# A change to a kernel

A Trainium2 kernel in raw Bass. Each change is traced through the code before it is run; then its result is given, and at the end why.

## The inputs

From the reference program:

~~~python
D_MODEL = 1024
BATCH = 1
SEQ = 2048
DEPTH = 1
DEC_BATCH = 8
DEC_SEQ = 16
PAST_LEN = 4096
CHUNK = 64
POOL_WINDOWS = (2, 4, 8, 16)
POOL_PAST = max(POOL_WINDOWS) - 1
POOL_WIDTH = D_MODEL // 4
POOL_GROUP = POOL_WIDTH // len(POOL_WINDOWS)
CONV_WIDTH = 3 * D_MODEL // 8
CONV_K = 31
SCONV_WIDTH = D_MODEL - POOL_WIDTH - CONV_WIDTH
SCONV_K = 3
MIX_WIDTH = POOL_WIDTH + CONV_WIDTH + SCONV_WIDTH
IN_WIDTH = POOL_WIDTH + 2 * CONV_WIDTH + 3 * SCONV_WIDTH
D_FF = -(-8 * D_MODEL // (3 * 256)) * 256
EPS = 1e-6
kernel_name = 'hybrid_pool_conv_streaming_step'
_drawn_inputs = setup_inputs
def setup_inputs(seed: int = 0) -> dict:
    key = jax.random.key(seed)
    ks = jax.random.split(key, 25)
    f32 = jnp.float32
    def nrm(k, shape, s):
        return jax.random.normal(k, shape, f32) * s
    D = D_MODEL
    return {
        'x_prompt': nrm(ks[0], (BATCH, SEQ, D), 1.0),
        'x_sample': nrm(ks[1], (DEC_BATCH, DEC_SEQ, D), 1.0),
        'c_prompt': nrm(ks[2], (BATCH, D), 1.0),
        'c_sample': nrm(ks[3], (DEC_BATCH, D), 1.0),
        'state_pool': nrm(ks[4], (DEPTH, DEC_BATCH, POOL_PAST, POOL_WIDTH), 1.0),
        'state_conv': nrm(ks[5], (DEPTH, DEC_BATCH, CONV_K - 1, CONV_WIDTH), 0.5),
        'state_sconv': nrm(ks[6], (DEPTH, DEC_BATCH, SCONV_K - 1, SCONV_WIDTH), 1.0),
        'w_ada': nrm(ks[7], (DEPTH, D, 6 * D), 0.5 * D ** -0.5),
        'b_ada': nrm(ks[8], (DEPTH, 6 * D), 0.02),
        'g_pre_mix': 1.0 + nrm(ks[9], (DEPTH, D), 0.05),
        'g_post_mix': 1.0 + nrm(ks[10], (DEPTH, D), 0.05),
        'g_pre_ffn': 1.0 + nrm(ks[11], (DEPTH, D), 0.05),
        'g_post_ffn': 1.0 + nrm(ks[12], (DEPTH, D), 0.05),
        'w_in': nrm(ks[13], (DEPTH, D, IN_WIDTH), D ** -0.5),
        'w_pool': nrm(ks[14], (DEPTH, len(POOL_WINDOWS), POOL_GROUP, POOL_GROUP), POOL_GROUP ** -0.5),
        's_pool': 1.0 + nrm(ks[15], (DEPTH, POOL_WIDTH), 0.05),
        'w_dw': nrm(ks[16], (DEPTH, CONV_K, CONV_WIDTH), CONV_K ** -0.5),
        'b_dw': nrm(ks[17], (DEPTH, CONV_WIDTH), 0.02),
        'ln_g': 1.0 + nrm(ks[18], (DEPTH, CONV_WIDTH), 0.05),
        'ln_b': nrm(ks[19], (DEPTH, CONV_WIDTH), 0.02),
        'w_sc': nrm(ks[20], (DEPTH, SCONV_K, SCONV_WIDTH), SCONV_K ** -0.5),
        'w_out': nrm(ks[21], (DEPTH, MIX_WIDTH, D), MIX_WIDTH ** -0.5),
        'w_gate': nrm(ks[22], (DEPTH, D, D_FF), D ** -0.5),
        'w_up': nrm(ks[23], (DEPTH, D, D_FF), D ** -0.5),
        'w_down': nrm(ks[24], (DEPTH, D_FF, D), D_FF ** -0.5),
    }
def setup_inputs(seed=0):
    import zlib
    import numpy as np
    out = dict(_drawn_inputs(seed))
    spreads = {}
    factors = {'g_post_mix': 3.474,
     'g_pre_ffn': 2.9,
     'g_post_ffn': 4.042,
     's_pool': 7.748,
     'b_dw': 8.0,
     'ln_g': 7.315,
     'ln_b': 37.401}
    for name, (base, spread) in spreads.items():
        noise = np.random.default_rng([zlib.crc32(name.encode()), seed]).standard_normal(out[name].shape)
        drawn = base * np.exp(spread * noise) if base else spread * noise
        out[name] = __import__('jax').numpy.asarray(drawn.astype(out[name].dtype))
    for name, factor in factors.items():
        out[name] = (out[name] * factor).astype(out[name].dtype)
    return out
~~~

## The kernel

This version passes the check below. Parts that the changes do not touch are left out, as marked.

~~~python
from contextlib import ExitStack
import concourse.bass as bass
from concourse import mybir
F32 = mybir.dt.float32
F32R = mybir.dt.float32r
BF16 = mybir.dt.bfloat16
ALU = mybir.AluOpType
ACT = mybir.ActivationFunctionType
P = 128
D = 1024
KD = D // P
T_SAMPLE, T_PROMPT = 128, 2048
SEQS, STEPS = 8, 16
TILES = (T_SAMPLE + T_PROMPT) // P
TB = 3
NB = -(-TILES // TB)
LAST_TB = TILES - TB * (NB - 1)
N = TB * P
EPS = 1e-6
ROWS = 1 + SEQS
MOD_K = 2 * ROWS + 1
# ... lines 22 to 25 left out
HIST, SHIST = TAPS - 1, STAPS - 1
# ... lines 27 to 34 stand in the diff
RING = 5
# ... lines 36 to 51 left out
SEQ = REST + T_GROUPS + POOL_GROUPS + ["mean"] + N_GROUPS + ["var"]
SEQ_LAST = REST + POOL_GROUPS + ["mean", "var"]
# ... lines 54 to 59 stand in the diff
NY1 = NPOOL + NSC
Y_ROW = {"g": 0, "a": NPOOL, "h": NPOOL + NCONV}
C_ID, C_EPS, C_NHALF = 0, P, P + TB
C_END = C_NHALF + TB
E_ONES, E_SELP, E_SELS, E_CNT = 0, P, 2 * P, 3 * P
# ... lines 65 to 72 stand in the diff
    def step(self, instruction):
        instruction.then_inc(self.sem, 1)
        self.n += 1
        return self.base + self.n
    def enter_loop(self):
        self.before, self.base, self.n = self.base + self.n, None, 0
# ... lines 79 to 83 left out
def is_first(b):
    return isinstance(b, int) and b == 0
def is_last(b):
    return isinstance(b, int) and b == NB - 1
def tiles_of(b):
    return LAST_TB if is_last(b) else TB
# ... lines 90 to 97 left out
def pos_in(b, j):
    return 3 * j if is_first(b) else j
def unit_in(b, j):
# ... lines 101 to 106 stand in the diff
    return isinstance(n, int) and n < UNITS0 and n % 3 == 2
# ... lines 108 to 114 left out
def build(nc, x_all, c_all, consts, consts_a, cols, gpost, b_ada, w_ada, w_mix, w_pool, w_gu, w_dn,
# ... lines 116 to 118 left out
    with ctx:
        def sb(name, shape, dt=F32, scope=ctx):
            return scope.enter_context(nc.sbuf_tensor(name, shape, dt))
        def sem(name):
            return ctx.enter_context(nc.semaphore(name))
        con = sb("con", [P, C_END])
        col = sb("col", [P, Q_END])
        shsc = sb("shsc", [P, 4, KD, ROWS])
        gate2 = sb("gate2", [P, D])
        gate2_first = sb("gate2_first", [P, D])
        raw = sb("raw", [P, RING, D])
        whi = sb("whi", [P, RING, D], F32R)
        wlo = sb("wlo", [P, RING, D], F32R)
# ... lines 132 to 134 left out
        xt = sb("xt", [P, TB, D])
        xr = sb("xr", [P, TB, D])
        junk = sb("junk", [P, D], BF16)
        ssq_x = sb("ssq_x", [P, TB])
        rstd_x = sb("rstd_x", [P, TB])
        ssq_m = sb("ssq_m", [P, TB])
        rstd_m = sb("rstd_m", [P, TB])
        ps = ctx.enter_context(nc.psum_tensor("ps", [P, 8, 512], F32))
# ... lines 143 to 165 left out
        x_landed = sem("x_landed")
        x_ssq = sem("x_ssq")
        pool_step = sem("pool_step")
        x_rstd = sem("x_rstd")
        xn_ready = sem("xn_ready")
# ... lines 171 to 173 left out
        work_full = sem("work_full")
        work_read = sem("work_read")
        act_step = sem("act_step")
# ... lines 177 to 190 left out
        mix_ssq = sem("mix_ssq")
        mix_rstd = sem("mix_rstd")
        res_landed = sem("res_landed")
        res_tiles = sem("res_tiles")
        stored = sem("stored")
        states_stored = sem("states_stored")
        gu_hi = sem("gu_hi")
        gate_lo = sem("gate_lo")
        up_lo = sem("up_lo")
        gu_used = sem("gu_used")
        dn_hi = sem("dn_hi")
        dn_lo = sem("dn_lo")
        dn_used = sem("dn_used")
# ... lines 204 to 209 left out
        gu_landed = [sem(f"gu_landed{i}") for i in range(4)]
        dn_landed = [sem(f"dn_landed{i}") for i in range(2)]
        x_v = x_all.rearrange("(n p) d -> p n d", p=P)
        x1_v = x1_all.rearrange("(n p) d -> p n d", p=P)
        y_v = y_all.rearrange("(n p) d -> p n d", p=P)
        def sequence(b):
            return SEQ_FIRST if is_first(b) else SEQ_LAST if is_last(b) else SEQ
# ... lines 217 to 230 left out
        def full_count(b, name):
            names = [x for x in NOT_PROJECTED if x in sequence(b)]
            return KD + len(NOT_PROJECTED) * b + (names.index(name) + 1)
        FULL_A = full_count(NB - 1, "var")
        A = ExitStack()
# ... lines 236 to 239 left out
        gate1 = sb("gate1", [P, D], scope=A)
        gate1_first = sb("gate1_first", [P, D], scope=A)
# ... lines 242 to 260 left out
        B = ExitStack()
        g_hi = sb("g_hi", [P, NF, N], F32R, scope=B)
        g_lo = sb("g_lo", [P, NF, N], F32R, scope=B)
        s_buf = sb("s_buf", [P, 2, N], scope=B)
        g_f = sb("g_f", [P, 2, N], scope=B)
        raw5 = sb("raw5", [P, D], scope=B)
# ... lines 267 to 275 stand in the diff
            return TB * (r - NB) + (TB + TILES + (t + 1 if t is not None else
                                             tiles_of(r - NB) if isinstance(r, int) else TB))
# ... lines 278 to 285 left out
        def mix_ps(t):
# ... lines 287 to 293 left out
        def norm_full(q, k):
            if isinstance(q, int) and q == 0:
                return k + 1
            if isinstance(q, int) and q < NB:
                return full_count(q - 1, f"t{k}")
            return FULL_A + KD * (q - NB) + k + 1
        def last_unit_in(s):
            return TOTAL - 1 - (TOTAL - 1 - s) % RING
        block = ctx.enter_context(nc.Block())
# ... lines 303 to 308 stand in the diff
                load_ada(n)
            sp.dma_start(con[:, :], consts).then_inc(const_landed, 16)
            sp.dma_start(con_a[:, :], consts_a).then_inc(const_landed, 16)
# ... lines 312 to 322 stand in the diff
                    last = n - RING
# ... lines 324 to 326 left out
                sp.dma_start(raw[:, s, :], src).then_inc(w_landed[s], 16)
            for j in range(NIN):
# ... lines 329 to 332 left out
                if j == 1:
                    for i in range(2):
                        sp.dma_start(xr[:, i, :], gpost[i:i + 1, :].to_broadcast([P, D])).then_inc(gpost_landed, 16)
# ... lines 336 to 339 left out
                    for c in range(NSC):
# ... lines 341 to 347 stand in the diff
            sp.wait_ge(w_pool_zeroed, 1)
# ... lines 349 to 352 left out
                load_w(1, j, w_mix[j])
# ... lines 354 to 374 stand in the diff
                sp.dma_start(x1_v[:, bass.ds(TB * b - TB, TB), :], xr[:, :, :]).then_inc(stored, 16)
# ... lines 376 to 390 left out
            for j in range(NSC):
# ... lines 392 to 398 stand in the diff
            sp.wait_ge(w_lo, lo_count(TOTAL - 1))
            def load_gu(b, m, par):
                sp.wait_ge(gate_lo, NF * b + m - 1)
                sp.dma_start(raw[:, 2 * par, :], w_gu[2 * m]).then_inc(gu_landed[2 * par], 16)
# ... lines 403 to 411 stand in the diff
                with sp.Fori(1, NF // 4 + 1) as i:
                    for par in range(2):
                        load_gu(b, 2 * i + par, par)
                sp.wait_ge(res_tiles, res_count(b + NB - 1, None))
                if isinstance(b, int) and b == 0:
                    sp.dma_start(x1_v[:, TB * (NB - 1):TILES, :], xr[:, 0:LAST_TB, :]).then_inc(stored, 16)
                    sp.wait_ge(states_stored, 16 * 2 * NMIX)
                    sp.wait_ge(w_used, TOTAL)
                else:
# ... lines 421 to 438 stand in the diff
            ffn_loads(0, TB)
# ... lines 440 to 443 left out
            sp.wait_ge(res_tiles, TB + 2 * TILES)
            sp.dma_start(y_v[:, TB * (NB - 1):TILES, :], xr[:, 0:LAST_TB, :]).then_inc(stored, 16)
            sp.wait_ge(stored, 16 * 2 * NB)
        @block.tensor
        def _(pe):
# ... lines 449 to 521 left out
            def token_major(a_hi, a_lo, b_hi, b_lo, k, nk, nt, left=None):
                for t in range(nt):
                    if left is not None:
                        pe.wait_ge(res_tiles, left + t + 1)
                    c = slice(t * P, (t + 1) * P)
                    for st, mv, first, end in ((a_hi, b_hi, k == 0, False), (a_hi, b_lo, False, False),
                                               (a_lo, b_hi, False, k == nk - 1)):
                        for h in range(2):
                            w = slice(512 * h, 512 * h + 512)
                            last = mm(ps[:, 2 + 2 * t + h, :], st[:, k, c], mv[:, w], first, end)
                return last
# ... lines 533 to 541 left out
            def stage_group(b, name, nt_next):
                nt = tiles_of(b)
                out = ps[:, bank_of(b, name), 0:nt * P]
                if name[0] == "t":
                    transposes(b + 1, int(name[1]), nt_next, bank_of(b, name), group(b, name) - (name != AGAIN))
                    return
                pe.wait_ge(work_read, group(b, name) - 1)
                if name == "mean":
                    pe.wait_ge(z_ready, NCONV * (b + 1))
                    for j in range(NCONV):
                        last = mm(out, ones, pslot("a", j)[:, 0:nt * P], j == 0, j == NCONV - 1)
                elif name == "var":
                    pe.wait_ge(zsq_ready, NCONV * (b + 1))
                    for j in range(NCONV):
                        last = mm(out, ones, zsq(j)[:, 0:nt * P], j == 0, j == NCONV - 1)
                else:
                    c = int(name[-1])
                    pe.wait_ge(pooled_ready, NPOOL * b + (c + 1))
                    last = mm(out, w_pl[:, c, :], pslot("g", c)[:, 0:nt * P], True, True)
                last.then_inc(work_full, 1)
            def mixer_block(b, nt_next):
# ... lines 563 to 567 left out
                if is_first(b):
# ... lines 569 to 579 left out
                    for name in POOL_GROUPS + ["mean", "var"]:
                        stage_group(b, name, nt_next)
# ... lines 582 to 594 stand in the diff
            with pe.Fori(1, NB - 2) as b:
# ... lines 596 to 615 left out
            def ffn_block(b, nt_next):
# ... lines 617 to 629 left out
                pe.wait_ge(res_tiles, res_count(b + NB - 1, None))
# ... lines 631 to 639 stand in the diff
            with pe.Fori(1, NB - 2) as b:
# ... lines 641 to 644 left out
        def _(act):
# ... lines 646 to 661 left out
            def split_unit(b, pos):
# ... lines 663 to 669 left out
                nc.scalar.activation(whi[:, s, :], raw[:, s, :], ACT.Copy).then_inc(w_hi, 1)
            LEAD = RING - 1
            def split_ahead(b, pos):
                n = pos + LEAD - stream_len(b)
                if n < 0:
# ... lines 675 to 699 stand in the diff
                    act.wait_ge(h_lo_ready, free)
# ... lines 701 to 703 left out
                nc.scalar.activation(h_f[:, k % 2, c:nt * P], ps[:, bank, c:nt * P], ACT.Identity,
                                     scale=shsc[:, 2 * ph + 1, k, 0:1], bias=shsc[:, 2 * ph, k, 0:1])\
                  .then_inc(work_read, 1)
            def h_split(k, nt, read):
# ... lines 708 to 714 stand in the diff
            x_normalise(0, TB)
# ... lines 716 to 723 left out
            def evacuate(b, j, at=None):
# ... lines 725 to 732 left out
                src = ps[:, bank_of(*(at or (b, j))), 0:nt * P]
# ... lines 734 to 756 left out
            def stage_group(b, name, nt_next):
# ... lines 758 to 770 left out
                elif name == "var":
# ... lines 772 to 777 left out
                    nc.scalar.activation(r, r, ACT.Exp, scale=-0.5).then_inc(seed_ready, 1)
                else:
                    c = int(name[-1])
                    nc.scalar.activation(pslot("g", c)[:, 0:nt * P], src, ACT.Copy,
                                         scale=col[:, Q_SP + c:Q_SP + c + 1]).then_inc(work_read, 1)
            def squares_of_centred(b):
                for j in range(NCONV):
                    w = slice(0, tiles_of(b) * P)
                    act.wait_ge(zc_ready, NCONV * b + (j + 1))
# ... lines 787 to 793 stand in the diff
                    act.wait_ge(zn_ready, NCONV * b + (j + 1))
                    nc.scalar.activation(pslot("a", j)[:, w], pslot("a", j)[:, w], ACT.Silu,
                                         scale=col[:, Q_LG + j:Q_LG + j + 1],
                                         bias=col[:, Q_LB + j:Q_LB + j + 1]).then_inc(yb_ready, 1)
                for i in range(NY1, NMIX):
                    y_split(b, i)
# ... lines 800 to 808 left out
            def mixer_block(b, nt_next):
                for j in range(ROT + 1, NIN):
                    if is_first(b):
                        ahead_first(j)
                    else:
# ... lines 814 to 820 stand in the diff
                    split_ahead(b + 1, j)
                    evacuate(b + 1, j, (b, f"n{j}") if j < ROT else None)
                if is_first(b):
# ... lines 824 to 832 left out
                    stage_group(b, "mean", nt_next)
# ... lines 834 to 860 stand in the diff
            own.enter_loop()
# ... lines 862 to 864 left out
            own.leave_loop(NB - 3, ACT_STEPS_A)
# ... lines 866 to 884 stand in the diff
                split()
                act.wait_ge(g_ready, NF * b + m + 1)
                nc.scalar.activation(g_hi[:, bass.ds(m, 1), 0:nt * P].rearrange("p a n -> p (a n)"),
                                     g_f[:, par, 0:nt * P], ACT.Copy).then_inc(g_hi_ready, 1)
            def ffn_block(b, nt_next):
                nt = tiles_of(b)
                mix_nt = LAST_TB if isinstance(b, int) and b == 0 else TB
                def split_two_on(m, par, i_times=None):
                    count = 16 * (NF // 2) * b + (i_times + 32 if i_times is not None else 16 * (m // 2) + 32)
                    act.wait_ge(gu_landed[2 * par], count)
                    nc.scalar.activation(whi[:, 2 * par, :], raw[:, 2 * par, :], ACT.Copy).then_inc(gu_hi, 1)
                    act.wait_ge(gu_used, 2 * NF * b + 2 * m + 2)
                    act.wait_ge(gu_landed[2 * par + 1], count)
                    nc.scalar.activation(whi[:, 2 * par + 1, :], raw[:, 2 * par + 1, :], ACT.Copy).then_inc(gu_hi, 1)
                with act.Fori(0, NF // 2 - 1) as i:
                    for par in range(2):
# ... lines 901 to 914 stand in the diff
                        act.wait_ge(work_full, FULL_A + KD * (b + 1) + (c + 1))
# ... lines 916 to 936 stand in the diff
            with act.Fori(1, NB - 2) as b:
                own.in_loop(b - 1, ACT_STEPS_B)
# ... lines 939 to 942 left out
        @block.gpsimd
# ... lines 944 to 954 stand in the diff
                nc.gpsimd.tensor_tensor(wlo[:, s, :], raw[:, s, :], whi[:, s, :].bitcast(F32), ALU.subtract)\
# ... lines 956 to 964 left out
            def h_rest(q, k, nt):
                pool.wait_ge(h_hi_ready, KD * q + (k + 1))
                nc.gpsimd.tensor_tensor(h_lo[:, k, 0:nt * P], h_f[:, k % 2, 0:nt * P],
                                        h_hi[:, k, 0:nt * P].bitcast(F32), ALU.subtract).then_inc(h_lo_ready, 1)
            def y_rest(b, i):
                w = slice(0, tiles_of(b) * P)
                pool.wait_ge(y_hi_ready, NMIX * b + (i + 1))
# ... lines 972 to 979 stand in the diff
# ... lines 980 to 984 left out
            def mixer_block(b, nt_next):
                for j in range(ROT + 1, NIN):
                    if is_first(b):
                        ahead_first(j)
# ... lines 989 to 996 stand in the diff
# ... lines 997 to 1001 left out
                    for i in range(1, 5):
                        y_rest(b, i)
                    lo_ahead(b + 1, 2)
# ... lines 1005 to 1020 stand in the diff
# ... lines 1021 to 1034 left out
            def lo_gate(b, m, par):
                pool.wait_ge(gu_hi, 2 * NF * b + 2 * m + 1)
                nc.gpsimd.tensor_tensor(wlo[:, 2 * par, :], raw[:, 2 * par, :], whi[:, 2 * par, :].bitcast(F32),
                                        ALU.subtract).then_inc(gate_lo, 1)
            def ffn_block(b, nt_next):
                with pool.Fori(1, NF // 2) as i:
# ... lines 1041 to 1056 stand in the diff
                steps.in_loop(b - 1, POOL_STEPS_B)
# ... lines 1058 to 1062 left out
        def _(dve):
# ... lines 1064 to 1067 left out
            tt = nc.vector.tensor_tensor
# ... lines 1069 to 1076 left out
            def columns(i, bank):
                dve.wait_ge(cols_full, i + 1)
                src = ps[:, bank, 0:2 * KD * MOD_K].rearrange("p (n m) -> p n m", m=MOD_K)
                dst = shsc[:, 2 * i:2 * i + 2, :, :].rearrange("p i k r -> p (i k) r")
# ... lines 1081 to 1120 left out
            def h_rest(q, k, nt):
                dve.wait_ge(h_hi_ready, KD * q + (k + 1))
                tt(h_lo[:, k, 0:nt * P], h_f[:, k % 2, 0:nt * P], h_hi[:, k, 0:nt * P].bitcast(F32), ALU.subtract)\
                    .then_inc(h_lo_ready, 1)
# ... lines 1125 to 1138 left out
            def mixers(b, nt_next):
# ... lines 1140 to 1272 left out
                dve.wait_ge(work_read, group(b, "mean") + 1)
# ... lines 1274 to 1281 stand in the diff
                after(own.step(tt(w, v, r, ALU.mult)))
                after(own.step(tt(w, w, r, ALU.mult)))
                after(own.step(nc.vector.tensor_scalar(w, w, -0.5, 1.5, ALU.mult, ALU.add)))
                after(own.step(tt(r, r, w, ALU.mult)))
                for j in range(NCONV):
                    z = pslot("a", j)[:, 0:nt * P]
                    tt(z, z, r, ALU.mult).then_inc(zn_ready, 1)
                if not is_last(b):
                    short_conv(b + 1, 0, lambda: None)
                w = slice(0, nt * P)
# ... lines 1292 to 1298 stand in the diff
            def keep_history(buf, j, n_hist, np_):
                own.step(nc.vector.tensor_copy(buf[:, j, 0:n_hist], buf[:, j, np_:np_ + n_hist]))
            def short_conv(b, j, between):
                nt, first = tiles_of(b), is_first(b)
# ... lines 1303 to 1328 left out
                tt(h[:, 0:nt * P], c[:, 0:nt * P], g[:, 0:nt * P], ALU.mult).then_inc(yc_ready, 1)
                between()
# ... lines 1331 to 1343 stand in the diff
                own.step(nc.vector.tensor_copy(gate_first[:, :], gate_[:, :]))
                for t in range(nt):
                    if t + 1 < nt:
                        ats.append(scaled(t + 1))
                    added(t, ats[t])
# ... lines 1349 to 1359 left out
            def lo_up(b, m, par):
                s = 2 * par + 1
                dve.wait_ge(gu_hi, 2 * NF * b + 2 * m + 2)
# ... lines 1363 to 1369 stand in the diff
                tt(g_f[:, par, 0:nt * P], ps[:, 2 * par + 1, 0:nt * P], s_buf[:, par, 0:nt * P], ALU.mult)\
# ... lines 1371 to 1377 left out
            def ffn_block(b, nt_next):
                nt = tiles_of(b)
                with dve.Fori(0, NF // 2 - 1) as i:
                    for par in range(2):
# ... lines 1382 to 1392 stand in the diff
                residual(NB + 1 + b, nt, gate2, gate2_first)
# ... lines 1394 to 1446 left out
    w_dn = np.asarray(w_down)[0].reshape(NF, P, D)
    wa = np.asarray(w_ada)[0].reshape(KD, P, 6, D).transpose(2, 0, 1, 3).reshape(6 * KD, P, D)
    def state_cols(a):
        bb, rows, ch = a.shape
# ... lines 1451 to 1473 left out
~~~

## The check

Each version is built for the chip and then run in the instruction-level simulator with its race detector on. The run must end, and the outputs must be finite and agree with the reference within bounds. A version can fail by a data race, a semaphore race, a deadlock, NaN or inf, wrong values, a read of memory that it has not written, or a refusal by the build. The simulator fills memory that was never written with NaN and refuses most reads of bytes that still belong to an earlier tile.

## Change 1, to the kernel above

~~~diff
--- before.py
+++ after.py
@@ -27,8 +27,8 @@
 NMIX = NPOOL + NCONV + NSC
 FF = 2816
 NF = FF // P
-ORDER = [("h", 0), ("c", 0), ("b", 0), ("a", 0), ("g", 0), ("h", 1), ("c", 1), ("b", 1),
-         ("a", 1), ("g", 1), ("a", 2), ("g", 2), ("h", 2), ("c", 2), ("b", 2), ("x", 0), ("x", 1)]
+ORDER = [("h", 0), ("c", 0), ("b", 0), ("a", 0), ("g", 0), ("a", 1), ("g", 1), ("h", 1), ("c", 1),
+         ("b", 1), ("a", 2), ("g", 2), ("h", 2), ("c", 2), ("b", 2), ("x", 0), ("x", 1)]
 NIN = len(ORDER)
 SLOT = {"a": 0, "g": 3, "h": 6, "c": 9, "b": 12}
 COL0 = {"x": 0, "a": 256, "g": 640, "h": 1024, "b": 1408, "c": 1792}
@@ -54,6 +54,7 @@
 AGAIN = "t3"
 STAGE_AFTER = {0: ["t0", "t1"], 1: ["t2"], 2: ["t3"], 3: ["t4"], 4: ["t5"], 5: ["t6", "t7"],
                6: ["pool0", "pool1"], 7: ["mean"]}
+STAGE_AFTER_LAST = {3: ["pool0", "pool1"], 4: ["mean"], 6: ["var"]}
 GROUPS = len(SEQ)
 NOT_PROJECTED = [x for x in SEQ if x not in REST + N_GROUPS]
 Y = [("h", 0), ("g", 0), ("g", 1), ("h", 1), ("h", 2), ("a", 0), ("a", 1), ("a", 2)]
@@ -65,8 +66,8 @@
 E_END = E_CNT + NPOOL * PAST
 Q_G1, Q_G2, Q_SP, Q_WDW, Q_BDW, Q_LG, Q_LB, Q_WSC = 0, 8, 16, 18, 18 + 93, 114, 117, 120
 Q_END = Q_WSC + 9
-HEAD, HEAD_FIRST = 8, 20
-ACT_STEPS_A, ACT_STEPS_B, POOL_STEPS_A, POOL_STEPS_B, VEC_STEPS_A, VEC_STEPS_B = 5, 4, 2, 2, 129, 4
+HEAD, HEAD_FIRST = 8, 12
+ACT_STEPS_A, ACT_STEPS_B, POOL_STEPS_A, POOL_STEPS_B, VEC_STEPS_A, VEC_STEPS_B = 1, 0, 3, 3, 129, 4
 class Steps:
     def __init__(self, sem):
         self.sem, self.base, self.n = sem, 0, 0
@@ -101,6 +102,10 @@
     return unit(b, pos_in(b, j))
 def at_out(b, k):
     return (NB, k) if is_last(b) else (b + 1, NIN + k)
+def splits_after(b, k):
+    return ({4: [0, 1, 2], 5: [3, 4]} if is_last(b) else {5: [0], 6: [1, 2], 7: [3]}).get(k, [])
+def after_chunk(b, k):
+    return (STAGE_AFTER_LAST if is_last(b) else STAGE_AFTER).get(k, [])
 def unit_out(b, k):
     return unit(*at_out(b, k))
 def by_vector(n):
@@ -267,9 +272,15 @@
         whi5 = sb("whi5", [P, D], F32R, scope=B)
         wlo5 = sb("wlo5", [P, D], F32R, scope=B)
         B.close()
-        dn_raw = [raw[:, 4, :], raw5[:, :]]
-        dn_whi = [whi[:, 4, :], whi5[:, :]]
-        dn_wlo = [wlo[:, 4, :], wlo5[:, :]]
+        dn_raw = [raw[:, 4, :], raw5[:, :]] + [raw[:, i, :] for i in range(4)]
+        dn_whi = [whi[:, 4, :], whi5[:, :]] + [whi[:, i, :] for i in range(4)]
+        dn_wlo = [wlo[:, 4, :], wlo5[:, :]] + [wlo[:, i, :] for i in range(4)]
+        def dn_slot(b, k):
+            return k % 6 if is_last(b) else k % 2
+        def dn_before(b, k):
+            return k - 6 if is_last(b) and k >= 6 else k - 2
+        def tiles_before(q, in_b):
+            return TB * q + (TILES - TB * NB if in_b else 0)
         def res_count(r, t):
             if isinstance(r, int) and r < NB:
                 return TB * (r + 1) + (t + 1 if t is not None else tiles_of(r))
@@ -303,6 +314,8 @@
         @block.sync
         def _(sp):
             sp.dma_start(c_sb[:, :, :], c_all).then_inc(c_landed, 16)
+            def one_tile(src, first, t):
+                return src[:, bass.ds(first + t, 1), :].rearrange("p a d -> p (a d)")
             def load_ada(n):
                 sp.dma_start(ada_raw[n % ADA_RAW], w_ada[n]).then_inc(ada_landed[n % ADA_RAW], 16)
             for n in range(ADA_RING):
@@ -312,11 +325,17 @@
             sp.dma_start(col[:, :], cols).then_inc(const_landed, 16)
             for n in range(ADA_RING, ADA_FIRST):
                 if n == KD:
-                    sp.dma_start(xt[:, :, :], x_v[:, 0:TB, :]).then_inc(x_landed, 16)
+                    for t in range(TB):
+                        sp.dma_start(xt[:, t, :], x_v[:, t, :]).then_inc(x_landed, 16)
                     sp.dma_start(mod[2 * ROWS:MOD_K, :], b_ada).then_inc(bias_landed, 16)
                 if n >= ADA_RAW:
                     sp.wait_ge(ada_lo, n - ADA_RAW + 1)
                 load_ada(n)
+            def load_x(src, first, nt):
+                for t in range(nt):
+                    sp.dma_start(xt[:, t, :], one_tile(src, first, t)).then_inc(x_landed, 16)
+            def load_res(src, first, t):
+                sp.dma_start(xr[:, t, :], one_tile(src, first, t)).then_inc(res_landed, 16)
             def load_w(b, pos, src):
                 n, s = unit(b, pos), slot(b, pos)
                 if not isinstance(n, int) or n >= RING:
@@ -341,7 +360,7 @@
                         sp.dma_start(su_s[:, c, :, 0:SHIST], st_sconv[:, c]).then_inc(state_landed, 16)
                 if j == 6:
                     sp.wait_ge(work_full, KD)
-                    sp.dma_start(xt[:, :, :], x_v[:, TB:2 * TB, :]).then_inc(x_landed, 16)
+                    load_x(x_v, TB, TB)
             AHEAD = 12
             for j in range(RING - 1):
                 load_w(1, j, w_mix[j])
@@ -354,21 +373,23 @@
             def mixer_loads(b, nt_next):
                 for j in range(AHEAD, UNITS):
                     load_w(b, j, w_mix[j])
-                    if j == 12:
-                        if nt_next:
-                            sp.wait_ge(work_full, full_count(b - 1, "t7"))
-                            sp.dma_start(xt[:, 0:nt_next, :], x_v[:, bass.ds(TB * b + TB, nt_next), :])\
-                              .then_inc(x_landed, 16)
-                        else:
-                            sp.wait_ge(work_full, full_count(b - 1, "t7"))
-                            sp.wait_ge(stored, 16)
-                            sp.dma_start(xt[:, :, :], x1_v[:, 0:TB, :]).then_inc(x_landed, 16)
-                    if j == 16:
-                        if not (isinstance(b, int) and b == 1):
-                            sp.wait_ge(stored, 16 * (b - 1))
-                        else:
-                            sp.wait_ge(res_tiles, TB)
-                        sp.dma_start(xr[:, :, :], x_v[:, bass.ds(TB * b - TB, TB), :]).then_inc(res_landed, 16)
+                    if j in (12, 13, 14)[0:nt_next or TB]:
+                        t = j - 12
+                        if t == 0:
+                            if nt_next or is_last(b):
+                                sp.wait_ge(work_full, full_count(b - 1, "t7"))
+                            if is_last(b):
+                                sp.wait_ge(stored, 16)
+                        rows, tile0 = (x1_v, 0) if is_last(b) else (x_v, TB * b + TB)
+                        sp.dma_start(xt[:, t, :], one_tile(rows, tile0, t)).then_inc(x_landed, 16)
+                    if j in (16, 18, 20):
+                        t = (j - 16) // 2
+                        if t == 0:
+                            if isinstance(b, int) and b == 1:
+                                sp.wait_ge(res_tiles, TB)
+                            else:
+                                sp.wait_ge(stored, 16 * (b - 1))
+                        load_res(x_v, TB * b - TB, t)
                 for j in range(NMIX if is_last(b) else AHEAD):
                     load_w(b + 1, j, w_mix[NIN + j] if is_last(b) else w_mix[j])
                 sp.wait_ge(res_tiles, TB * (b + 1))
@@ -392,7 +413,8 @@
                 sp.dma_start(o_sconv_p[:, j], su[:, j, last_n:last_n + SHIST]).then_inc(states_stored, 16)
                 sp.dma_start(o_sconv_s[:, j], su_s[:, j, :, STEPS:]).then_inc(states_stored, 16)
             sp.wait_ge(stored, 16 * (NB - 1))
-            sp.dma_start(xr[:, 0:LAST_TB, :], x_v[:, TB * (NB - 1):TILES, :]).then_inc(res_landed, 16)
+            for t in range(LAST_TB):
+                load_res(x_v, TB * (NB - 1), t)
             for i in range(4):
                 sp.wait_ge(w_lo, lo_count(last_unit_in(i)))
                 sp.dma_start(raw[:, i, :], w_gu[i]).then_inc(gu_landed[i], 16)
@@ -403,9 +425,12 @@
                 sp.wait_ge(up_lo, NF * b + m - 1)
                 sp.dma_start(raw[:, 2 * par + 1, :], w_gu[2 * m + 1]).then_inc(gu_landed[2 * par + 1], 16)
             def load_dn(b, k):
-                if not (isinstance(b, int) and b == 0 and k < 2):
-                    sp.wait_ge(dn_lo, NF * b + (k - 1))
-                sp.dma_start(dn_raw[k % 2], w_dn[k]).then_inc(dn_landed[k % 2], 16)
+                s = dn_slot(b, k)
+                if is_last(b) and 2 <= k < 6:
+                    sp.wait_ge(up_lo if k % 2 else gate_lo, NF * b + NF - 1 + (k - 2) // 2)
+                elif not (is_first(b) and k < 2):
+                    sp.wait_ge(dn_lo, NF * b + dn_before(b, k) + 1)
+                sp.dma_start(dn_raw[s], w_dn[k]).then_inc((dn_landed + gu_landed)[s], 16)
             def ffn_loads(b, nt_next):
                 nt_prev = LAST_TB if isinstance(b, int) and b == 0 else TB
                 nt = tiles_of(b)
@@ -421,18 +446,19 @@
                     sp.dma_start(y_v[:, bass.ds(TB * b - TB, TB), :], xr[:, :, :]).then_inc(stored, 16)
                 load_dn(b, 0)
                 load_dn(b, 1)
+                if nt_next:
+                    sp.wait_ge(work_full, norm_full(NB + b, KD - 1))
+                    load_x(x1_v, TB * b + TB, nt_next)
                 with sp.Fori(NF // 4 + 1, NF // 2) as i:
                     for par in range(2):
                         load_gu(b, 2 * i + par, par)
-                sp.wait_ge(stored, 16 * NB + 16 * b)
-                sp.dma_start(xr[:, 0:nt, :], x1_v[:, bass.ds(TB * b, nt), :]).then_inc(res_landed, 16)
-                if nt_next:
-                    sp.wait_ge(work_full, norm_full(NB + b, KD - 1))
-                    sp.dma_start(xt[:, 0:nt_next, :], x1_v[:, bass.ds(TB * b + TB, nt_next), :])\
-                      .then_inc(x_landed, 16)
                 for k in range(2, NF):
+                    if k == 6:
+                        sp.wait_ge(stored, 16 * NB + 16 * b)
+                    if k in (6, 8, 10)[0:nt]:
+                        load_res(x1_v, TB * b, (k - 6) // 2)
                     load_dn(b, k)
-                    if k == 9 and nt_next:
+                    if k == 11 and nt_next:
                         for i in range(4):
                             sp.wait_ge(up_lo if i % 2 else gate_lo, NF * b + NF - 1 + i // 2)
                             sp.dma_start(raw[:, i, :], w_gu[i]).then_inc(gu_landed[i], 16)
@@ -582,13 +608,12 @@
                     return
                 for k in range(NMIX):
                     mix_out(b - 1, k)
-                    for name in STAGE_AFTER[k]:
-                        if name in sequence(b):
-                            stage_group(b, name, nt_next)
+                    for name in after_chunk(b, k):
+                        stage_group(b, name, nt_next)
                 if nt_next:
                     for j in range(ROT):
                         project(b + 1, j, (b, f"n{j}"))
-                stage_group(b, "var", nt_next)
+                    stage_group(b, "var", nt_next)
             for j in range(ROT):
                 project_first(j)
             mixer_block(0, TB)
@@ -631,9 +656,9 @@
                 for k in range(NF):
                     pe.wait_ge(dn_lo, NF * b + k + 1)
                     pe.wait_ge(g_lo_ready, NF * b + k + 1)
-                    token_major(g_hi, g_lo, dn_whi[k % 2], dn_wlo[k % 2], k, NF, nt).then_inc(dn_used, 1)
-                    c = (k - 3) // 2
-                    if nt_next and k % 2 and 0 <= c < KD:
+                    token_major(g_hi, g_lo, dn_whi[dn_slot(b, k)], dn_wlo[dn_slot(b, k)], k, NF, nt).then_inc(dn_used, 1)
+                    c = (k - 4) // 2
+                    if nt_next and k % 2 == 0 and 0 <= c < KD:
                         q = NB + 1 + b
                         transposes(q, c, nt_next, c % 2, None if c < 2 else norm_group(q, c) - 1)
             ffn_block(0, TB)
@@ -675,25 +700,32 @@
                     split_unit(b, pos + LEAD)
                 elif not (isinstance(b, int) and b == NB):
                     split_unit(b + 1, n)
-            def mean_squares(src, dst, nt, done):
+            def mean_squares(src, dst, nt, before, done):
                 for t in range(nt):
-                    i = nc.scalar.activation(junk[:, :], src(t), ACT.Square, scale=D ** -0.5,
-                                             accum_out=dst[:, t:t + 1])
-                    if t == nt - 1:
-                        i.then_inc(done, 1)
-                    else:
-                        act.wait_ge(act_step, own.step(i))
-            def x_squares(q, nt):
-                act.wait_ge(x_landed, 16 * (q + 1))
-                mean_squares(lambda t: xt[:, t, :], ssq_x, nt, x_ssq)
-            def mix_squares(nt):
-                mean_squares(mix_ps, ssq_m, nt, mix_ssq)
+                    mean_square(src(t), dst, t, before, done)
+            def mean_square(src, dst, t, before, done):
+                if t:
+                    act.wait_ge(done, before + t)
+                nc.scalar.activation(junk[:, :], src, ACT.Square, scale=D ** -0.5, accum_out=dst[:, t:t + 1])\
+                  .then_inc(done, 1)
+            def x_square(q, t, in_b):
+                before = tiles_before(q, in_b)
+                act.wait_ge(x_landed, 16 * (before + t + 1))
+                mean_square(xt[:, t, :], ssq_x, t, before, x_ssq)
+            def x_squares(q, nt, in_b):
+                for t in range(nt):
+                    x_square(q, t, in_b)
+            def mix_squares(q, nt, in_b):
+                mean_squares(mix_ps, ssq_m, nt, tiles_before(q, in_b), mix_ssq)
+            def x_normalise_tile(q, t, nt):
+                if t == 0:
+                    act.wait_ge(x_rstd, q + 1)
+                i = nc.scalar.activation(xt[:, t, :], xt[:, t, :], ACT.Copy, scale=rstd_x[:, t:t + 1])
+                if t == nt - 1:
+                    i.then_inc(xn_ready, 1)
             def x_normalise(q, nt):
-                act.wait_ge(x_rstd, q + 1)
                 for t in range(nt):
-                    i = nc.scalar.activation(xt[:, t, :], xt[:, t, :], ACT.Copy, scale=rstd_x[:, t:t + 1])
-                    if t == nt - 1:
-                        i.then_inc(xn_ready, 1)
+                    x_normalise_tile(q, t, nt)
             def modulate(q, k, nt, bank, ph, full, free, sample=False):
                 act.wait_ge(work_full, full)
                 if free is not None:
@@ -708,7 +740,7 @@
                 act.wait_ge(work_read, read)
                 nc.scalar.activation(h_hi[:, k, 0:nt * P], h_f[:, k % 2, 0:nt * P], ACT.Copy).then_inc(h_hi_ready, 1)
             ada_group(0)
-            x_squares(0, TB)
+            x_squares(0, TB, False)
             ada_group(1)
             act.wait_ge(ada_used, KD)
             ada_evacuate(0, 0)
@@ -787,7 +819,7 @@
                     nc.scalar.activation(zsq(j)[:, w], pslot("a", j)[:, w], ACT.Square).then_inc(zsq_ready, 1)
             def mix_ready_squares(b):
                 act.wait_ge(w_used, unit_out(b - 1, NMIX - 1) + 1)
-                mix_squares(TB)
+                mix_squares(b - 1, TB, False)
             def conformer_out(b):
                 w = slice(0, tiles_of(b) * P)
                 for j in range(NCONV):
@@ -814,7 +846,7 @@
                         split_ahead(b, j)
                         evacuate(b, j)
                     if j == 10:
-                        x_squares(b + 1, nt_next or TB)
+                        x_squares(b + 1, nt_next or TB, is_last(b))
                     if j == 13:
                         x_normalise(b + 1, nt_next or TB)
                 def project_next(j):
@@ -834,27 +866,30 @@
                     y_split(b, 3)
                 else:
                     for k in range(NMIX):
-                        names = [x for x in STAGE_AFTER[k] if x in sequence(b)]
+                        names = after_chunk(b, k)
                         for name in names:
                             stage_group(b, name, nt_next)
+                            if name == "mean" and is_last(b):
+                                squares_of_centred(b)
                         split_ahead(b, NIN + k)
                         for name in names:
                             if name[0] == "t":
                                 h_split(int(name[1]), nt_next, group(b, name) + 1)
-                        for i in {5: [0], 6: [1, 2], 7: [3]}.get(k, []):
+                        for i in splits_after(b, k):
                             y_split(b, i)
-                    if nt_next:
-                        project_next(0)
+                    if is_last(b):
+                        conformer_out(b)
+                        mix_ready_squares(b)
+                        return
+                    project_next(0)
                 squares_of_centred(b)
                 y_split(b, 4)
                 if not is_first(b):
                     mix_ready_squares(b)
-                    if nt_next:
-                        project_next(1)
+                    project_next(1)
                 stage_group(b, "var", nt_next)
-                if nt_next:
-                    project_next(2)
-                    conformer_out(b)
+                project_next(2)
+                conformer_out(b)
             for j in range(ROT + 1):
                 ahead_first(j)
             mixer_block(0, TB)
@@ -866,19 +901,24 @@
             mixer_block(NB - 2, LAST_TB)
             mixer_block(NB - 1, 0)
             act.wait_ge(w_used, unit_in(NB - 1, NIN - 1) + 1)
-            conformer_out(NB - 1)
             for k in range(KD):
                 modulate(NB, k, TB, (k + 1) % 2, 1, FULL_A + k + 1, KD * NB + k - 1, True)
                 h_split(k, TB, WORK_A + k + 1)
                 if k < NMIX - LEAD:
                     split_ahead(NB, k)
             def split_dn(b, k):
-                act.wait_ge(dn_landed[k % 2], 16 * (NF // 2) * b + 16 * (k // 2 + 1))
-                if not (isinstance(b, int) and b == 0 and k < 2):
-                    act.wait_ge(dn_used, NF * b + (k - 1))
+                s = dn_slot(b, k)
+                if is_last(b):
+                    act.wait_ge((dn_landed + gu_landed)[s], 16 * (NF // 2) * (NB - 1 if s < 2 else NB) + 16 * (k // 6 + 1))
+                else:
+                    act.wait_ge(dn_landed[s], 16 * (NF // 2) * b + 16 * (k // 2 + 1))
+                if is_last(b) and 2 <= k < 6:
+                    act.wait_ge(gu_used, 2 * NF * b + 2 * NF - 4 + (k - 2) + 1)
+                elif not (is_first(b) and k < 2):
+                    act.wait_ge(dn_used, NF * b + dn_before(b, k) + 1)
                 elif k == 0:
                     act.wait_ge(w_used, TOTAL)
-                nc.scalar.activation(dn_whi[k % 2], dn_raw[k % 2], ACT.Copy).then_inc(dn_hi, 1)
+                nc.scalar.activation(dn_whi[s], dn_raw[s], ACT.Copy).then_inc(dn_hi, 1)
             def hidden(b, m, par, nt, split):
                 act.wait_ge(gu_used, 2 * NF * b + 2 * m + 1)
                 nc.scalar.activation(s_buf[:, par, 0:nt * P], ps[:, 2 * par, 0:nt * P], ACT.Silu).then_inc(silu_ready, 1)
@@ -901,14 +941,20 @@
                         hidden(b, 2 * i + par, par, nt, lambda: split_two_on(2 * i + par, par, 16 * i))
                 for par in range(2):
                     hidden(b, NF - 2 + par, par, nt, lambda: split_dn(b, par))
-                if nt_next:
-                    x_squares(NB + 1 + b, nt_next)
-                    x_normalise(NB + 1 + b, nt_next)
+                ahead = 5 if is_last(b) else 2
+                for k in range(2, ahead):
+                    split_dn(b, k)
                 for k in range(NF):
-                    if k + 2 < NF:
-                        split_dn(b, k + 2)
-                    c = (k - 3) // 2
-                    if nt_next and k % 2 and 0 <= c < KD:
+                    if k + ahead < NF:
+                        split_dn(b, k + ahead)
+                    for t in {0: [0, 1], 1: [2]}.get(k, []):
+                        if t < nt_next:
+                            x_square(NB + 1 + b, t, True)
+                    for t in {2: [0], 3: [1, 2]}.get(k, []):
+                        if t < nt_next:
+                            x_normalise_tile(NB + 1 + b, t, nt_next)
+                    c = (k - 4) // 2
+                    if nt_next and k % 2 == 0 and 0 <= c < KD:
                         q = NB + 1 + b
                         if c == 0:
                             act.wait_ge(gu_used, 2 * NF * b + 2 * NF)
@@ -916,21 +962,21 @@
                         act.wait_ge(h_lo_ready, KD * q + (c - 1))
                         nc.scalar.activation(h_f[:, c % 2, 0:nt_next * P], ps[:, c % 2, 0:nt_next * P], ACT.Identity,
                                              scale=shsc[:, 3, c, 0:1], bias=shsc[:, 2, c, 0:1]).then_inc(work_read, 1)
-                    if nt_next and k % 2 == 0 and 0 <= (k - 4) // 2 < KD and k >= 4:
-                        c = (k - 4) // 2
+                    if nt_next and k % 2 and 0 <= (k - 5) // 2 < KD:
+                        c = (k - 5) // 2
                         h_split(c, nt_next, WORK_A + KD * (b + 1) + c + 1)
                     if nt_next and k >= NF - 4:
                         s = k - (NF - 4)
                         act.wait_ge(gu_landed[s], 16 * (NF // 2) * (b + 1) + 16)
                         nc.scalar.activation(whi[:, s, :], raw[:, s, :], ACT.Copy).then_inc(gu_hi, 1)
                 act.wait_ge(dn_used, NF * (b + 1))
-                mix_squares(nt)
+                mix_squares(NB + b, nt, True)
             for s in range(4):
                 act.wait_ge(gu_landed[s], 16)
                 act.wait_ge(w_used, last_unit_in(s) + 1)
                 nc.scalar.activation(whi[:, s, :], raw[:, s, :], ACT.Copy).then_inc(gu_hi, 1)
             act.wait_ge(w_used, TOTAL)
-            mix_squares(LAST_TB)
+            mix_squares(NB - 1, LAST_TB, False)
             act.wait_ge(states_stored, 16 * 2 * NMIX)
             ffn_block(0, TB)
             own.enter_loop()
@@ -944,11 +990,16 @@
         def _(pool):
             nc.gpsimd.memset(c_hl[:, :, :].bitcast(F32), 0.0).then_inc(pad_zeroed, 1)
             steps = Steps(pool_step)
-            def rstd(ssq, out, nt, done):
-                at = steps.step(nc.gpsimd.tensor_tensor(ssq[:, 0:nt], ssq[:, 0:nt], con[:, C_EPS:C_EPS + nt], ALU.add))
+            def rstd(ssq, out, t0, t1, done):
+                w, n = slice(t0, t1), t1 - t0
+                at = steps.step(nc.gpsimd.tensor_tensor(ssq[:, w], ssq[:, w], con[:, C_EPS:C_EPS + n], ALU.add))
                 pool.wait_ge(pool_step, at)
-                nc.gpsimd.tensor_tensor(out[:, 0:nt], ssq[:, 0:nt], con[:, C_NHALF:C_NHALF + nt], ALU.pow)\
+                nc.gpsimd.tensor_tensor(out[:, w], ssq[:, w], con[:, C_NHALF:C_NHALF + n], ALU.pow)\
                   .then_inc(done, 1)
+            def mix_rstds(q, nt, in_b):
+                for t0, t1 in ((0, 1), (1, nt)):
+                    pool.wait_ge(mix_ssq, tiles_before(q, in_b) + t1)
+                    rstd(ssq_m, rstd_m, t0, t1, mix_rstd)
             def lo(b, pos):
                 s = slot(b, pos)
                 pool.wait_ge(w_hi, unit(b, pos) + 1)
@@ -972,8 +1023,8 @@
                 nc.gpsimd.tensor_tensor(y_lo[:, i, w], y_src(i)[:, w], y_hi[:, i, w].bitcast(F32), ALU.subtract)\
                   .then_inc(y_lo_ready, 1)
             pool.wait_ge(const_landed, 48)
-            pool.wait_ge(x_ssq, 1)
-            rstd(ssq_x, rstd_x, TB, x_rstd)
+            pool.wait_ge(x_ssq, TB)
+            rstd(ssq_x, rstd_x, 0, TB, x_rstd)
             for j in range(LEAD):
                 if not by_vector(j):
                     lo(0, j)
@@ -989,8 +1040,9 @@
                     else:
                         lo_ahead(b, j)
                     if j == 11:
-                        pool.wait_ge(x_ssq, b + 2)
-                        rstd(ssq_x, rstd_x, nt_next or TB, x_rstd)
+                        n = nt_next or TB
+                        pool.wait_ge(x_ssq, tiles_before(b + 1, is_last(b)) + n)
+                        rstd(ssq_x, rstd_x, 0, n, x_rstd)
                 if is_first(b):
                     for k in range(KD):
                         h_rest(b + 1, k, nt_next)
@@ -1005,16 +1057,15 @@
                     return
                 for k in range(NMIX):
                     lo_ahead(b, NIN + k)
-                    for name in STAGE_AFTER[k]:
-                        if name[0] == "t" and nt_next:
+                    for name in after_chunk(b, k):
+                        if name[0] == "t":
                             h_rest(b + 1, int(name[1]), nt_next)
-                    for i in {5: [0], 6: [1, 2], 7: [3]}.get(k, []):
+                    for i in splits_after(b, k):
                         y_rest(b, i)
                 if nt_next:
                     lo_ahead(b + 1, 0)
-                y_rest(b, 4)
-                pool.wait_ge(mix_ssq, b)
-                rstd(ssq_m, rstd_m, TB, mix_rstd)
+                    y_rest(b, 4)
+                mix_rstds(b - 1, TB, False)
                 if nt_next:
                     lo_ahead(b + 1, 1)
                     lo_ahead(b + 1, 2)
@@ -1041,16 +1092,14 @@
                     for par in range(2):
                         lo_gate(b, 2 * i + par, par)
                 if nt_next:
-                    pool.wait_ge(x_ssq, NB + b + 2)
-                    rstd(ssq_x, rstd_x, nt_next, x_rstd)
+                    pool.wait_ge(x_ssq, tiles_before(NB + 1 + b, True) + nt_next)
+                    rstd(ssq_x, rstd_x, 0, nt_next, x_rstd)
                     for par in range(2):
                         lo_gate(b + 1, par, par)
-                pool.wait_ge(mix_ssq, NB + b + 1)
-                rstd(ssq_m, rstd_m, tiles_of(b), mix_rstd)
+                mix_rstds(NB + b, tiles_of(b), True)
             for par in range(2):
                 lo_gate(0, par, par)
-            pool.wait_ge(mix_ssq, NB)
-            rstd(ssq_m, rstd_m, LAST_TB, mix_rstd)
+            mix_rstds(NB - 1, LAST_TB, False)
             ffn_block(0, TB)
             steps.enter_loop()
             with pool.Fori(1, NB - 2) as b:
@@ -1274,8 +1323,6 @@
                 for j in range(NCONV):
                     z = pslot("a", j)[:, 0:nt * P]
                     tt(z, z, pslot("g", 2)[:, 0:nt * P], ALU.subtract).then_inc(zc_ready, 1)
-                if is_last(b):
-                    residual(b, TB, gate1, gate1_first)
                 dve.wait_ge(seed_ready, b + 1)
                 r, v, w = (pslot(*x)[:, 0:nt * P] for x in (("b", 2), ("g", 2), ("g", 0)))
                 dve.wait_ge(y_lo_ready, NY1 * b + (Y.index(("g", 0)) + 1))
@@ -1292,7 +1339,7 @@
                 for i in range(NY1, NMIX):
                     dve.wait_ge(y_hi_ready, NMIX * b + (i + 1))
                     tt(y_lo[:, i, w], y_src(i)[:, w], y_hi[:, i, w].bitcast(F32), ALU.subtract).then_inc(yb_lo_ready, 1)
-                if not first and not is_last(b):
+                if not first:
                     residual(b, TB, gate1, gate1_first)
             def gate_factors():
                 dve.wait_ge(gpost_landed, 32)
@@ -1331,13 +1378,16 @@
                 if not is_last(b):
                     keep_history(su, j, SHIST, np_)
             def residual(r, nt, gate_, gate_first):
-                dve.wait_ge(mix_rstd, r)
-                dve.wait_ge(res_landed, 16 * r)
+                in_b = gate_ is gate2
+                res = tiles_before(r - 1, in_b)
                 def scaled(t):
+                    if t < 2:
+                        dve.wait_ge(mix_rstd, 2 * r - 1 + t)
                     return own.step(stt(mix_ps(t), mix_ps(t), rstd_m[:, t:t + 1],
                                         (gate_ if t else gate_first)[:, :], ALU.mult, ALU.mult))
                 def added(t, at):
                     after(at)
+                    dve.wait_ge(res_landed, 16 * (res + t + 1))
                     tt(xr[:, t, :], mix_ps(t), xr[:, t, :], ALU.add).then_inc(res_tiles, 1)
                 ats = [scaled(0)]
                 after(ats[0])
@@ -1363,7 +1413,8 @@
                 tt(wlo[:, s, :], raw[:, s, :], whi[:, s, :].bitcast(F32), ALU.subtract).then_inc(up_lo, 1)
             def lo_dn(b, k):
                 dve.wait_ge(dn_hi, NF * b + k + 1)
-                tt(dn_wlo[k % 2], dn_raw[k % 2], dn_whi[k % 2].bitcast(F32), ALU.subtract).then_inc(dn_lo, 1)
+                s = dn_slot(b, k)
+                tt(dn_wlo[s], dn_raw[s], dn_whi[s].bitcast(F32), ALU.subtract).then_inc(dn_lo, 1)
             def hidden(b, m, par, nt, split):
                 dve.wait_ge(silu_ready, NF * b + m + 1)
                 dve.wait_ge(gu_used, 2 * NF * b + 2 * m + 2)
@@ -1382,11 +1433,14 @@
                         hidden(b, 2 * i + par, par, nt, lambda: lo_up(b, 2 * i + par + 2, par))
                 for par in range(2):
                     hidden(b, NF - 2 + par, par, nt, lambda: lo_dn(b, par))
+                ahead = 5 if is_last(b) else 2
+                for k in range(2, ahead):
+                    lo_dn(b, k)
                 for k in range(NF):
-                    if k + 2 < NF:
-                        lo_dn(b, k + 2)
-                    if nt_next and k >= 5 and k % 2 and (k - 5) // 2 < KD:
-                        h_rest(NB + 1 + b, (k - 5) // 2, nt_next)
+                    if k + ahead < NF:
+                        lo_dn(b, k + ahead)
+                    if nt_next and k >= 6 and k % 2 == 0 and (k - 6) // 2 < KD:
+                        h_rest(NB + 1 + b, (k - 6) // 2, nt_next)
                 if nt_next:
                     for par in range(2):
                         lo_up(b + 1, par, par)
~~~

### Trace

1. The diff in order.
- `ORDER` moves the index-1 chunks. `STAGE_AFTER_LAST`, `splits_after` and `after_chunk` give the last mixer block its own schedule.
- `HEAD_FIRST` is 12; the Act steps become 1 and 0, the Pool steps 3 and 3.
- `dn_slot`, `dn_before` and the longer `dn_raw/whi/wlo` lists give a six-slot ring in the last FFN block. `tiles_before` counts tiles.
- Sync: `xt` and `xr` load one tile per DMA, on `x_landed` and `res_landed`. `load_dn` is re-slotted and `load_x` moves earlier.
- PE: groups come from `after_chunk`, "var" moves in the last block, and FFN transposes move to even k.
- Act: per-tile squares on `x_ssq`/`mix_ssq`, re-timed normalise, last-block order, `split_dn`.
- Pool: `rstd` on a column range; `mix_rstds` in two parts.
- Vector: last residual moved; `residual` waits per tile; `lo_dn` and `h_rest` are re-timed.

2. Tile arithmetic. TILES = 17, TB = 3, NB = 6, LAST_TB = 2. `tiles_before(q, False)` = 3q, and `tiles_before(6, True)` = 18 + (17 - 18) = 17. Phase A loads 3+3+3+3+3+2 = 17 x tiles, so phase B's first wait, 16*(17+1), names the right total. The res base for r = 7 is `tiles_before(6, True)` = 17, and 17 residual tiles were loaded. Totals agree.

3. Step counters. The old Act total of 5 per A trip held 2 for x squares and 2 for mix squares; both now use `done`, leaving 1. In B, 4 - 4 = 0. Pool takes one step for x and two for mix, 3 in each phase. These match.

4. Does `mix_rstd` line up? Each residual has two increments, and r waits `2 * r - 1 + t`: r = 1 waits 1 then 2, r = 6 waits 11 then 12. Tile 2 adds no wait but its column was written by the second call, `(1, nt)`. With nt = 2 the ranges are (0,1) and (1,2). Pool's `t1` wait counts Act's one-at-a-time increments. Vector writing banks 2 and 3 while Act squares tile 1 in banks 4 and 5 touches separate banks.

5. The six-slot ring in block 5. k = 2 reuses raw[0]: Sync waits `gate_lo >= NF*b + 21`, which is m = 20, the last gate unit in slot 0. k = 3 waits the same number on `up_lo`; k = 4 and 5 wait 22. Act waits `gu_used >= 2*NF*b + 41` for k = 2, the gate matmul of m = 20, before writing whi[0]. At k = 6, `dn_before` = 0 and `dn_lo >= NF*b + 1` frees slot 0. Landing counts: slots 2 to 5 have received 66 gu loads, `16 * 11 * 6`, plus 16 for k < 6. Slots 0 and 1 have 55 earlier loads. The ring is consistent, with one load in flight per semaphore.

6. Could the earlier `load_x` in `ffn_loads` read x1 rows before their store? At b = 0 it reads tiles 3 to 5, and Sync has already waited `stored >= 16 * (NB - 1)`. Tiles 15 and 16 are read at b = 4, after block 0 waited `16 * NB`. The x1 rows are stored. Overwriting `xt` follows `norm_full(NB + b, KD - 1)`.

7. Last mixer block. After chunk 4 PE does "mean", Act evacuates it and calls `squares_of_centred`. Vector subtracts without needing the residual. PE's "var" comes after chunk 6. Splits 0 to 2 run at k = 4 and 3, 4 at k = 5, and Pool's `y_rest` uses the same list. Act then runs `conformer_out` before `mix_ready_squares`; Vector now calls `residual` after the conformer halves, so neither waits for the other backwards. The bodies of `y_split`, `mix_out` and the Vector prefix are left out, so their waits cannot be closed here.

8. Act's `mean_square` keeps `junk` and accumulator ordering by waiting `done >= before + t` for t > 0. The first square of each set has no such wait, and neither had the earlier form; the cross-call order rests on the intervening waits in each path, such as `x_rstd` before normalise.

9. The per-tile x loads. At n == KD Sync runs `for t in range(TB): sp.dma_start(xt[:, t, :], x_v[:, t, :]).then_inc(x_landed, 16)`. No wait stands between the three, so all three are in flight on one semaphore whose total will be 48. Act's `x_square(0, 0, False)` waits `x_landed >= 16 * (0 + 0 + 1)` = 16, then reads `xt[:, 0, :]`. Must those 16 come from tile 0? The destination has 128 partitions, so each DMA can spread over 16 engines, each adding 1 as it finishes. The Trainium skill's page "DMA: Bandwidth & Descriptors" says completion is not FIFO per issuing engine, and that with two DMAs in flight on one semaphore a wait for the first count can be filled by the second's early completions. For instance, 10 increments from tile 0 and 6 from tile 1 reach 16 with parts of tile 0 missing. For t = 1 the wait is 32 out of a possible 48, equally open. Only t = 2, at 48, names all loads.

10. Is there another wait that saves it? Between Sync's loads and Act's squares the printed code has `ada_group(0)`, which concerns other semaphores. The mod bias DMA goes to `bias_landed`. Nothing printed on Act before the first square observes 48. The former code had one load per count and waited 16*(q+1), with the next load gated by the transposes. That closure is gone.

11. The same form recurs. `load_x(x_v, TB, TB)` sends three back to back. In `mixer_loads`, tiles 12, 13 and 14 are separated only by `load_w` waits, which concern weights. `load_res` gives `res_landed` two or three loads, and `added(t, ...)` waits `16 * (res + t + 1)` before reading `xr[:, t, :]`. In phase A's last residual two loads go out back to back. `const_landed` at 48 and `gpost_landed` at 32, also multi-DMA semaphores in view, are waited only at the full total.

12. Weighing. Slot, step and tile counts hold, and no deadlock or illegal operand appears in the printed lines. The fault met first is Act's wait for 16 on `x_landed` with three loads outstanding, which different increments can meet. It is structural, although a simulator completing one queue's DMAs in order would give right numbers. The forecast is a report of a semaphore race there, ahead of any report on the bytes of `xt`.

Verdict before the run: it fails with a semaphore race (chance of passing: 30 in 100).

### Result

The version failed with a semaphore race.

~~~text
SemaphoreRace: Activation (I-7113) waits for semaphore $121 x_landed >= 16, which can be met by SP (I-64) (incremented it to 16) and also by SP (I-66) (incremented it to 48): on hardware the wait may pass after either.
~~~

## Trying a fix

Step 9 found it: SP's I-64 raises x_landed to 16 and I-66 to 48, either can meet Activation's I-7113 wait for 16. Step 11's `res_landed` loads have the same form. Each tile needs its own semaphore, keeping the early reads; tile 2 skips one round before phase B.

~~~diff
--- before.py
+++ after.py
@@ -169,5 +169,5 @@
         w_lo = sem("w_lo")
         w_used = sem("w_used")
-        x_landed = sem("x_landed")
+        x_landed = [sem(f"x_landed{t}") for t in range(TB)]
         x_ssq = sem("x_ssq")
         pool_step = sem("pool_step")
@@ -196,5 +196,5 @@
         mix_ssq = sem("mix_ssq")
         mix_rstd = sem("mix_rstd")
-        res_landed = sem("res_landed")
+        res_landed = [sem(f"res_landed{t}") for t in range(TB)]
         res_tiles = sem("res_tiles")
         stored = sem("stored")
@@ -282,4 +282,6 @@
         def tiles_before(q, in_b):
             return TB * q + (TILES - TB * NB if in_b else 0)
+        def loads_of_tile(q, t, in_b):
+            return q + (0 if in_b and t >= LAST_TB else 1)
         def res_count(r, t):
             if isinstance(r, int) and r < NB:
@@ -327,5 +329,5 @@
                 if n == KD:
                     for t in range(TB):
-                        sp.dma_start(xt[:, t, :], x_v[:, t, :]).then_inc(x_landed, 16)
+                        sp.dma_start(xt[:, t, :], x_v[:, t, :]).then_inc(x_landed[t], 16)
                     sp.dma_start(mod[2 * ROWS:MOD_K, :], b_ada).then_inc(bias_landed, 16)
                 if n >= ADA_RAW:
@@ -334,7 +336,7 @@
             def load_x(src, first, nt):
                 for t in range(nt):
-                    sp.dma_start(xt[:, t, :], one_tile(src, first, t)).then_inc(x_landed, 16)
+                    sp.dma_start(xt[:, t, :], one_tile(src, first, t)).then_inc(x_landed[t], 16)
             def load_res(src, first, t):
-                sp.dma_start(xr[:, t, :], one_tile(src, first, t)).then_inc(res_landed, 16)
+                sp.dma_start(xr[:, t, :], one_tile(src, first, t)).then_inc(res_landed[t], 16)
             def load_w(b, pos, src):
                 n, s = unit(b, pos), slot(b, pos)
@@ -382,5 +384,5 @@
                                 sp.wait_ge(stored, 16)
                         rows, tile0 = (x1_v, 0) if is_last(b) else (x_v, TB * b + TB)
-                        sp.dma_start(xt[:, t, :], one_tile(rows, tile0, t)).then_inc(x_landed, 16)
+                        sp.dma_start(xt[:, t, :], one_tile(rows, tile0, t)).then_inc(x_landed[t], 16)
                     if j in (16, 18, 20):
                         t = (j - 16) // 2
@@ -711,5 +713,5 @@
             def x_square(q, t, in_b):
                 before = tiles_before(q, in_b)
-                act.wait_ge(x_landed, 16 * (before + t + 1))
+                act.wait_ge(x_landed[t], 16 * loads_of_tile(q, t, in_b))
                 mean_square(xt[:, t, :], ssq_x, t, before, x_ssq)
             def x_squares(q, nt, in_b):
@@ -1380,5 +1382,4 @@
             def residual(r, nt, gate_, gate_first):
                 in_b = gate_ is gate2
-                res = tiles_before(r - 1, in_b)
                 def scaled(t):
                     if t < 2:
@@ -1388,5 +1389,5 @@
                 def added(t, at):
                     after(at)
-                    dve.wait_ge(res_landed, 16 * (res + t + 1))
+                    dve.wait_ge(res_landed[t], 16 * loads_of_tile(r - 1, t, in_b))
                     tt(xr[:, t, :], mix_ps(t), xr[:, t, :], ALU.add).then_inc(res_tiles, 1)
                 ats = [scaled(0)]
~~~

Each semaphore now counts one tile's loads, and the next load of that tile follows the transposes or the store that consumed it, so a wait names one DMA. The counts are the new risk: tile 2 has five loads in phase A against six for the others, which the helper subtracts. Four more semaphores should fit. A fault in the reordered last blocks may still be hidden, yet a pass is more likely. Chance of passing: 77 in 100.

The patched version passed the check.

The pass bears out the cause and the tile-2 count in `loads_of_tile`. The patched version was not run on a chip. The patch cures the fault: each semaphore has one load in flight, and tile 0 can still be read before tiles 1 and 2 land. It gives up no part of the change and costs four semaphores. The `res_landed` edits had no run of their own, so they are not proven to be needed by the check.

## Why change 1 failed

The deciding rule is on the Trainium skill's page "DMA: Bandwidth & Descriptors": up to 16 engines each add 1 independently, so loads in flight on one semaphore can fill each other's count. Before the change, one DMA filled `xt` and the next waited for a `work_full` count, so each multiple of 16 was a full count.

A chip could be harmed: Act may square rows of `xt` that have not landed, and the page records stale reads from this pattern. Wrong output was not shown by a run.

The trace in hindsight. Step 9 decided it.

One slip is in step 11: "tiles 12, 13 and 14". Those are values of `j`; the tiles are t = 0, 1, 2, since `t = j - 12`. The finding there is unaffected.

Step 11's second point, partial `res_landed` counts, was never reported by a run: the failing run named `x_landed`; the patched version changes both. Step 7 left `y_split`, `mix_out` and the Vector prefix open as left-out lines. The patched version keeps that schedule, so the pass settles those doubts for the check, as it does the ring counts of step 5. Step 12's remark on a simulator completing in order was a guess that no run tested.

To carry over. When one DMA is split into several, either give each load in flight its own semaphore or check that each wait names the total of all loads that may be in flight, since a partial count does not identify which load landed.
